# Row normalisation over four row buffers with its low-part subtractions shared between Vector and GpSimd, and one-hot gate work placed inside the first expert tiles

A Trainium2 kernel in raw Bass, reviewed for correctness before it was run.

## The reference

~~~python
import jax, jax.numpy as jnp
from jax import lax
import numpy as np
D_MODEL = 1024
BATCH = 1
SEQ = 1024
DEPTH = 1
RET_HEADS = 4
RET_DK = 128
RET_DV = 256
RET_CHUNK = 128
RET_QK = RET_HEADS * RET_DK
RET_V = RET_HEADS * RET_DV
ROPE_BASE = 10000.0
CONV_WIDTH = 1024
CONV_K = 3
IN_SPLITS = (RET_QK, RET_QK, RET_V, RET_V, CONV_WIDTH, CONV_WIDTH, CONV_WIDTH, D_MODEL, D_MODEL)
IN_WIDTH = 2 * RET_QK + 2 * RET_V + 3 * CONV_WIDTH + 2 * D_MODEL
PEER_HEADS = 8
PEER_NKEYS = 128
PEER_NEXPERTS = PEER_NKEYS * PEER_NKEYS
PEER_QDIM = 256
PEER_HALF = PEER_QDIM // 2
PEER_TOPK = 16
PEER_TOK_BLOCK = 128
PLE_DIM = 256
EPS = 1e-6
kernel_name = "hybrid_retention_shortconv_peer_block"
def rms_norm(x, g):
    xf = x.astype(jnp.float32)
    y = xf * lax.rsqrt(jnp.mean(xf * xf, axis=-1, keepdims=True) + EPS)
    return (y * g.astype(jnp.float32)).astype(x.dtype)
def rotary(x):
    s, half = x.shape[1], x.shape[-1] // 2
    inv = ROPE_BASE ** (-jnp.arange(half, dtype=jnp.float32) / half)
    ang = jnp.arange(s, dtype=jnp.float32)[:, None] * inv[None, :]
    cos = jnp.cos(ang)[None, :, None, :]
    sin = jnp.sin(ang)[None, :, None, :]
    x1, x2 = x[..., :half], x[..., half:]
    out = jnp.concatenate([x1 * cos - x2 * sin, x1 * sin + x2 * cos], axis=-1)
    return out.astype(x.dtype)
def chunkwise_retention(q, k, v):
    b, s, h, dk = q.shape
    dv = v.shape[-1]
    c = RET_CHUNK
    n = s // c
    log_gamma = jnp.log1p(-(2.0 ** (-5.0 - jnp.arange(h, dtype=jnp.float32))))
    pos = jnp.arange(c, dtype=jnp.float32)
    diff = pos[:, None] - pos[None, :]
    causal = diff >= 0
    decay = jnp.where(causal[None], jnp.exp(log_gamma[:, None, None] * jnp.where(causal, diff, 0.0)[None]), 0.0)
    xi = jnp.exp(log_gamma[:, None] * (pos[None, :] + 1.0))
    zeta = jnp.exp(log_gamma[:, None] * (c - 1.0 - pos[None, :]))
    chunk_decay = jnp.exp(log_gamma * c)
    qc = q.reshape(b, n, c, h, dk)
    kc = k.reshape(b, n, c, h, dk)
    vc = v.reshape(b, n, c, h, dv)
    scores = jnp.einsum('bnihd,bnjhd->bnhij', qc, kc).astype(jnp.float32) * decay[None, None]
    intra = jnp.einsum('bnhij,bnjhe->bnihe', scores, vc.astype(jnp.float32))
    kv = jnp.einsum('bnjhd,hj,bnjhe->bnhde', kc.astype(jnp.float32), zeta, vc.astype(jnp.float32))
    def step(state, kv_n):
        return state * chunk_decay[None, :, None, None] + kv_n, state
    init = jnp.zeros((b, h, dk, dv), jnp.float32)
    _, prev = lax.scan(step, init, jnp.moveaxis(kv, 1, 0))
    prev = jnp.moveaxis(prev, 0, 1)
    cross = jnp.einsum('bnihd,hi,bnhde->bnihe', qc.astype(jnp.float32), xi, prev)
    return (intra + cross).reshape(b, s, h, dv)
def head_group_norm(y):
    mu = jnp.mean(y, axis=-1, keepdims=True)
    yc = y - mu
    return yc * lax.rsqrt(jnp.mean(yc * yc, axis=-1, keepdims=True) + EPS)
def causal_short_conv(z, w, bias):
    width = z.shape[-1]
    y = lax.conv_general_dilated(z, w[:, None, :].astype(z.dtype), window_strides=(1,),
                                 padding=[(CONV_K - 1, 0)],
                                 dimension_numbers=('NWC', 'WIO', 'NWC'),
                                 feature_group_count=width)
    return y + bias.astype(z.dtype)
def peer_ffn(a, w_q, k1, k2, u, v):
    b, s, d = a.shape
    t = b * s
    af = a.reshape(t, d)
    q = (af @ w_q).reshape(t, PEER_HEADS, 2, PEER_HALF)
    s1 = jnp.einsum('thd,hnd->thn', q[:, :, 0], k1).astype(jnp.float32)
    s2 = jnp.einsum('thd,hnd->thn', q[:, :, 1], k2).astype(jnp.float32)
    v1, i1 = lax.top_k(s1, PEER_TOPK)
    v2, i2 = lax.top_k(s2, PEER_TOPK)
    cand_s = (v1[..., :, None] + v2[..., None, :]).reshape(t, PEER_HEADS, PEER_TOPK * PEER_TOPK)
    cand_i = (i1[..., :, None] * PEER_NKEYS + i2[..., None, :]).reshape(t, PEER_HEADS, PEER_TOPK * PEER_TOPK)
    top_s, top_pos = lax.top_k(cand_s, PEER_TOPK)
    idx = jnp.take_along_axis(cand_i, top_pos, axis=-1)
    gate = jax.nn.softmax(top_s, axis=-1)
    n_sel = PEER_HEADS * PEER_TOPK
    nb = t // PEER_TOK_BLOCK
    idx = idx.reshape(nb, PEER_TOK_BLOCK, n_sel)
    gate = gate.reshape(nb, PEER_TOK_BLOCK, n_sel)
    xb_all = af.reshape(nb, PEER_TOK_BLOCK, d)
    def block(args):
        xb, ib, gb = args
        ue = jnp.take(u, ib, axis=0)
        act = jax.nn.gelu(jnp.einsum('td,ted->te', xb, ue).astype(jnp.float32), approximate=False)
        ve = jnp.take(v, ib, axis=0)
        return jnp.einsum('te,ted->td', (gb * act).astype(xb.dtype), ve)
    out = lax.map(block, (xb_all, idx, gate))
    return out.reshape(b, s, d)
def setup_inputs(seed: int = 0) -> dict:
    key = jax.random.key(seed)
    ks = jax.random.split(key, 24)
    f32 = jnp.float32
    nrm = lambda k, shape, scale: jax.random.normal(k, shape, f32) * scale
    return {
        "x": nrm(ks[0], (BATCH, SEQ, D_MODEL), 1.0),
        "p": nrm(ks[1], (DEPTH, BATCH, SEQ, PLE_DIM), 1.0),
        "g_mix": 1.0 + nrm(ks[2], (DEPTH, D_MODEL), 0.01),
        "w_in": nrm(ks[3], (DEPTH, D_MODEL, IN_WIDTH), D_MODEL ** -0.5),
        "conv_w": nrm(ks[4], (DEPTH, CONV_K, CONV_WIDTH), CONV_K ** -0.5),
        "conv_b": nrm(ks[5], (DEPTH, CONV_WIDTH), 0.01),
        "w_ret_up": nrm(ks[6], (DEPTH, RET_V, D_MODEL), RET_V ** -0.5),
        "w_conv_up": nrm(ks[7], (DEPTH, CONV_WIDTH, D_MODEL), CONV_WIDTH ** -0.5),
        "w_out": nrm(ks[8], (DEPTH, D_MODEL, D_MODEL), D_MODEL ** -0.5),
        "g_ffn": 1.0 + nrm(ks[9], (DEPTH, D_MODEL), 0.01),
        "w_peer_q": nrm(ks[10], (DEPTH, D_MODEL, PEER_HEADS * PEER_QDIM), D_MODEL ** -0.5),
        "peer_k1": nrm(ks[11], (DEPTH, PEER_HEADS, PEER_NKEYS, PEER_HALF), PEER_HALF ** -0.5),
        "peer_k2": nrm(ks[12], (DEPTH, PEER_HEADS, PEER_NKEYS, PEER_HALF), PEER_HALF ** -0.5),
        "peer_u": nrm(ks[13], (DEPTH, PEER_NEXPERTS, D_MODEL), D_MODEL ** -0.5),
        "peer_v": nrm(ks[14], (DEPTH, PEER_NEXPERTS, D_MODEL), 0.5),
        "g_ple": 1.0 + nrm(ks[15], (DEPTH, D_MODEL), 0.01),
        "w_ple_proj": nrm(ks[16], (DEPTH, PLE_DIM, D_MODEL), PLE_DIM ** -0.5),
        "w_ple_gate": nrm(ks[17], (DEPTH, D_MODEL, D_MODEL), D_MODEL ** -0.5),
        "g_final": 1.0 + nrm(ks[18], (D_MODEL,), 0.01),
    }
def reference(x, p, g_mix, w_in, conv_w, conv_b, w_ret_up, w_conv_up, w_out, g_ffn,
              w_peer_q, peer_k1, peer_k2, peer_u, peer_v, g_ple, w_ple_proj, w_ple_gate, g_final):
    b, s, d = x.shape
    offsets = np.cumsum(IN_SPLITS)[:-1].tolist()
    h = x
    for i in range(DEPTH):
        a = rms_norm(h, g_mix[i])
        proj = a @ w_in[i]
        q, k, v, g_ret, cb, cc, ch, gate_r, gate_c = jnp.split(proj, offsets, axis=-1)
        q = rotary(q.reshape(b, s, RET_HEADS, RET_DK))
        k = rotary(k.reshape(b, s, RET_HEADS, RET_DK)) * (RET_DK ** -0.5)
        v = v.reshape(b, s, RET_HEADS, RET_DV)
        ret = head_group_norm(chunkwise_retention(q, k, v)).reshape(b, s, RET_V)
        ret = (jax.nn.silu(g_ret.astype(jnp.float32)) * ret).astype(x.dtype)
        y_ret = ret @ w_ret_up[i]
        z = causal_short_conv(cc * ch, conv_w[i], conv_b[i])
        y_conv = (cb * z) @ w_conv_up[i]
        merged = jax.nn.sigmoid(gate_r) * y_ret + jax.nn.sigmoid(gate_c) * y_conv
        h = h + merged @ w_out[i]
        h = h + peer_ffn(rms_norm(h, g_ffn[i]), w_peer_q[i], peer_k1[i], peer_k2[i], peer_u[i], peer_v[i])
        ple = p[i] @ w_ple_proj[i]
        h = h + jax.nn.sigmoid(rms_norm(h, g_ple[i]) @ w_ple_gate[i]) * ple
    return rms_norm(h, g_final)
_drawn_inputs = setup_inputs
def setup_inputs(seed=0):
    import zlib
    import numpy as np
    out = dict(_drawn_inputs(seed))
    spreads = {}
    factors = {'conv_b': 3.753, 'g_ffn': 2.716, 'g_ple': 8.0, 'g_final': 5.812}
    for name, (base, spread) in spreads.items():
        noise = np.random.default_rng([zlib.crc32(name.encode()), seed]).standard_normal(out[name].shape)
        drawn = base * np.exp(spread * noise) if base else spread * noise
        out[name] = __import__('jax').numpy.asarray(drawn.astype(out[name].dtype))
    for name, factor in factors.items():
        out[name] = (out[name] * factor).astype(out[name].dtype)
    return out
~~~

## The kernel before

This version passed the check below.

Parts that the change does not touch are left out, as marked.

~~~python
from contextlib import ExitStack
import numpy as np
import concourse.bass as bass
from concourse import mybir
F32 = mybir.dt.float32
F32R = mybir.dt.float32r
BF16 = mybir.dt.bfloat16
U32 = mybir.dt.uint32
ALU = mybir.AluOpType
ACT = mybir.ActivationFunctionType
AX_X = mybir.AxisListType.X
P = 128
D = 1024
T = 1024
DC = D // P
HALF = 512
HEADS, DK, DV = 4, 128, 256
CHUNK = 128
NCH = T // CHUNK
PH, NKEYS, TOPK = 8, 128, 16
TT = T // P
PLE = 256
EPS = 1e-6
LOWEST = -3.0e38
NE = NKEYS
R_PAIR = 0
M1_PAIR = R_PAIR + 3 * HEADS
C_PAIR = M1_PAIR + DC
M2_PAIR = C_PAIR + 3 * DC // 2
O_PAIR = M2_PAIR + DC
Q_PAIR = O_PAIR + DC // 2
A_PAIR = Q_PAIR + PH
P_PAIR = A_PAIR + NE // 2
B_PAIR = P_PAIR + 1
F_PAIR = B_PAIR + NE // 2
PAIRS = F_PAIR + DC // 2
P_MAIN = P_PAIR
F_MAIN = P_MAIN + DC // 2
F_TILE = 2 * B_PAIR
FIRST_QUARTERS = [(), (), (), (0,), (1, 2), (3, 4), (5,), (6,)]
SELECT_AT = 2
TB = 32
OH = 8
EG = 4
FIRST_HEAD = [("kT", 1), ("scores", 0), ("v0", 0), ("v1", 1), ("kv0", 0), ("kv1", 1)]
HEAD = [("o0", 0), ("o1", 1), ("mean", 0), ("kT", 1), ("scores", 0), ("var", 1), ("v0", 0),
        ("v1", 1), ("kv0", 0), ("kv1", 1)]
LAST = [("o0", 0), ("o1", 1), ("mean", 0), ("var", 1)]
# ... lines 49 to 67 left out
SCRATCH_R = (1 + 3 + 5 * (HEADS - 1) + 2, 3 + 5 * (HEADS - 1) + 2)
FILLED_R = sum(SCRATCH_R)
# ... lines 70 to 72 left out
FILLED_Q = FILLED_R + 1 + 2 * PH
def select_scratch(tt):
    return Scratch([("sel", 1)], FILLED_Q + tt, (0, SCRATCH_R[1] + PH + tt))
FILLED_A = FILLED_Q + TT
# ... lines 77 to 95 left out
def build(nc, x_t, p_t, stream, key_t, gains, conv_c, rope, head_c, shape_c, out_t,
          score_d, act_d, gate_d):
    with ExitStack() as ctx:
        def sem(name):
            return ctx.enter_context(nc.semaphore(name))
        def psum(name):
            return ctx.enter_context(nc.psum_tensor(name, [P, 2 * HALF], F32))
        base = (nc.sbuf_base + 31) // 32 * 32
        place = {"at": base}
        def put(name, shape, dt, at=None):
            size = int(np.prod(shape[1:])) * (2 if dt == BF16 else 4)
            size = (size + 31) // 32 * 32
# ... lines 108 to 143 left out
        lay = region(set2)
        mix_hi = lay("mix_hi", [P, DC, T], F32R)
        mix_lo = lay("mix_lo", [P, DC, T], F32R)
        lay = region(res0)
        res = lay("res", [P, DC, T], F32)
        lay = region(tmp0)
        sqb = lay("sqb", [P, 2, T], F32)
        nt0 = lay("nt0", [P, T], F32)
        nt1 = lay("nt1", [P, T], F32)
        nt2 = lay("nt2", [P, T], F32)
        lay = region(tmp0)
        sg = lay("sg", [P, T], F32)
        pbuf = lay("pbuf", [P, T + 2], F32)
        z = lay("z", [P, T], F32)
        lay = region(tmp0)
        p_hi = lay("p_hi", [P, 2, T], F32R)
# ... lines 160 to 228 left out
        sq_done = sem("sq_done")
        sq_added = sem("sq_added")
        std_done = sem("std_done")
        row_made = sem("row_made")
        row_hi = sem("row_hi")
        row_lo = sem("row_lo")
        dve_step = sem("dve_step")
        headc_in = sem("headc_in")
        kq_ready = sem("kq_ready")
        qxi_ready = sem("qxi_ready")
        states_ready = sem("states_ready")
        ysum_ready = sem("ysum_ready")
        centered = sem("centered")
# ... lines 242 to 284 left out
        def _(sp):
            def load(pair, s):
                sp.dma_start(raw[:, s, :], stream[bass.ds(2 * pair + s, 1)].rearrange("a p n -> p (a n)")) \
                    .then_inc(raw_in[s], 16)
            for c in range(DC):
                sp.dma_start(res[:, c, :], x_t[c * P:(c + 1) * P, :]).then_inc(x_in[c], 16)
            load(0, 0)
            sp.dma_start(gain[:, :, :], gains).then_inc(consts_in, 16)
            load(0, 1)
            sp.dma_start(ident[:, :], shape_c[0]).then_inc(consts_in, 16)
# ... lines 295 to 299 left out
            with sp.Fori(1, B_PAIR) as pair:
                for s in range(2):
                    sp.wait_ge(tile_split, 2 * pair + s - 1)
                    load(pair, s)
            for s in range(2):
                sp.wait_ge(tile_split, 2 * B_PAIR + s - 1)
                load(B_PAIR, s)
            with sp.Fori(1, NE // 2) as i:
# ... lines 308 to 313 left out
            with sp.Fori(1, DC // 2) as i:
                for s in range(2):
                    sp.wait_ge(tile_split, F_TILE + 2 * i + s - 1)
                    load(F_PAIR + i, s)
            for c in range(DC):
                sp.wait_ge(out_ready, c + 1)
                sp.dma_start(out_t[c * P:(c + 1) * P, :], res[:, c, :]).then_inc(out_st, 16)
            sp.wait_ge(out_st, 16 * DC)
        @block.gpsimd
        def _(pool):
            def split(pair, s, tile, peeled):
                pool.wait_ge(raw_in[s], 16 * pair + 16)
                if not peeled:
                    pool.wait_ge(tile_done, tile - 1)
                pool.sem_inc(passed_pool, 1)
                pool.tensor_copy(w_hi[:, s, :], raw[:, s, :]).then_inc(hi_made, 1)
                pool.wait_ge(hi_made, tile + 1)
                pool.tensor_tensor(w_lo[:, s, :], raw[:, s, :], w_hi[:, s, :].bitcast(F32), ALU.subtract) \
                    .then_inc(tile_split, 1)
            split(0, 0, 0, True)
            split(0, 1, 1, True)
            with pool.Fori(1, B_PAIR) as pair:
                for s in range(2):
                    split(pair, s, 2 * pair + s, False)
            pool.wait_ge(tile_done, 2 * A_PAIR + NE)
            with pool.Fori(0, NE // EG) as b:
                for k in range(EG):
                    s = k % 2
                    pool.wait_ge(raw_in[s], 16 * (B_PAIR + 2 * b + k // 2) + 16)
                    pool.wait_ge(b_filled, 16 * b + 8 * (k // 2) + 8)
                    pool.sem_inc(passed_pool, 1)
                    pool.tensor_copy(v_hi[:, k, :], raw[:, s, :]).then_inc(v_hi_made, 1)
                    pool.wait_ge(v_hi_made, EG * b + k + 1)
                    pool.tensor_tensor(v_lo[:, k, :], raw[:, s, :], v_hi[:, k, :].bitcast(F32), ALU.subtract) \
                        .then_inc(v_split, 1)
            with pool.Fori(0, DC // 2) as i:
                for s in range(2):
                    split(F_PAIR + i, s, F_TILE + 2 * i + s, False)
        @block.tensor
        def _(pe):
            def tile_mm(tile, use, s, rhs_hi, rhs_lo, ready=None):
                pe.wait_ge(tile_split, tile + 1)
                pe.wait_ge(main_drained[s], use + 1)
                for c in range(DC):
                    if ready is not None:
                        pe.wait_ge(row_lo, ready + c + 1)
                    for wt, rows in ((w_hi, rhs_hi), (w_hi, rhs_lo), (w_lo, rhs_hi)):
                        for half in range(2):
                            last = pe.matmul(main[s][:, half * HALF:(half + 1) * HALF],
                                             wt[:, s, c * P:(c + 1) * P],
                                             rows[:, c, half * HALF:(half + 1) * HALF],
                                             start=(c == 0 and wt is w_hi and rows is rhs_hi),
                                             stop=(c == DC - 1 and wt is w_lo))
# ... lines 367 to 399 left out
                for n in range(NCH):
                    last = pe.transpose(slot[:, n * P:(n + 1) * P], rows[:, n * P:(n + 1) * P], ident[:, :])
                last.then_inc(scr_filled, 1)
            def head(h, first=False):
                m = retention_scratch(h)
                tile, use = 6 * h, 3 * h
                tile_mm(tile, use, 0, a_hi, a_lo, ready=0 if first else None)
                if not first:
                    pe.wait_ge(states_ready, h)
                    pe.wait_ge(scr_drained[0], m.free("o0"))
                    out_part(m, h, 0)
                tile_mm(tile + 1, use, 1, a_hi, a_lo)
                if not first:
# ... lines 413 to 426 left out
                if not first:
                    pe.wait_ge(ysqsum_ready, h)
                    column_mean(m, "var", ones_v, nt2)
                pe.wait_ge(main_drained[0], use + 3)
                to_tokens(m, "v0", vrow)
                tile_mm(tile + 4, use + 2, 0, a_hi, a_lo)
                pe.wait_ge(main_drained[1], use + 3)
                to_tokens(m, "v1", vrow)
                tile_mm(tile + 5, use + 2, 1, a_hi, a_lo)
# ... lines 436 to 448 left out
            out_part(m, HEADS, 1)
            pe.wait_ge(ysum_ready, HEADS)
            column_mean(m, "mean", ones_v, nt2)
            tile_mm(2 * M1_PAIR, M1_PAIR, 0, a_hi, a_lo)
            pe.wait_ge(ysqsum_ready, HEADS)
            column_mean(m, "var", ones_v, nt2)
            tile_mm(2 * M1_PAIR + 1, M1_PAIR, 1, mix_hi, mix_lo, ready=DC)
            with pe.Fori(1, DC) as n:
                tile_mm(2 * (M1_PAIR + n), M1_PAIR + n, 0, a_hi, a_lo)
                tile_mm(2 * (M1_PAIR + n) + 1, M1_PAIR + n, 1, mix_hi, mix_lo)
            with pe.Fori(0, DC // 2) as i:
                for k in range(6):
                    pair = C_PAIR + 3 * i + k // 2
# ... lines 462 to 464 left out
            tile_mm(2 * M2_PAIR + 1, M2_PAIR, 1, mix_hi, mix_lo)
            with pe.Fori(1, DC) as n:
                tile_mm(2 * (M2_PAIR + n), M2_PAIR + n, 0, a_hi, a_lo)
                tile_mm(2 * (M2_PAIR + n) + 1, M2_PAIR + n, 1, mix_hi, mix_lo)
            with pe.Fori(0, DC // 2) as i:
                for s in range(2):
                    tile_mm(2 * (O_PAIR + i) + s, O_PAIR + i, s, a_hi, a_lo, ready=2 * DC if s == 0 else None)
            pe.wait_ge(sq_added, 2 * DC)
            column_mean(NORM1, "stat", ones_d, nt2)
            def key_scores(h, s):
                m = query_scratch(h)
                pe.wait_ge(main_drained[s], Q_PAIR + h + 2)
                slot = fill(m, f"s{s}")
                for t in range(TT):
                    last = pe.matmul(slot[:, t * P:(t + 1) * P], qrow[:, s, t * P:(t + 1) * P],
                                     keys[:, bass.ds(2 * h + s, 1), :].rearrange("p a n -> p (a n)"),
                                     start=True, stop=True)
                last.then_inc(scr_filled, 1)
            def queries(h, first=False):
                tile_mm(2 * (Q_PAIR + h), Q_PAIR + h, 0, mix_hi, mix_lo, ready=3 * DC if first else None)
                if not first:
                    key_scores(h - 1, 1)
                tile_mm(2 * (Q_PAIR + h) + 1, Q_PAIR + h, 1, mix_hi, mix_lo)
                key_scores(h, 0)
            pe.wait_ge(keys_in, 16)
            queries(0, True)
            with pe.Fori(1, PH) as h:
                queries(h)
            key_scores(PH - 1, 1)
            def quarter(m, sel=None):
                for w in range(2):
                    pe.wait_ge(oh_hi_ready, 2 * m + w + 2)
# ... lines 497 to 504 left out
                    last.then_inc(gates_filled, 1)
            def select(tt, first=False):
                m = select_scratch(tt)
                pe.wait_ge(picked_ready, tt + 1)
                if not first:
                    pe.wait_ge(gates_drained, 32 * tt)
                slot = fill(m, "sel")
                for k in range(3):
                    last = pe.transpose(slot[:, k * P:(k + 1) * P], picked[:, k, :], ident[:, :])
                last.then_inc(scr_filled, 1)
                return m
            def expert_tile(tt, i, q):
                pair = A_PAIR + 8 * tt + 2 * i + q // 2
                tile_mm(2 * pair + q % 2, pair, q % 2, mix_hi, mix_lo)
            pe.wait_ge(scr_drained[0], query_scratch(PH - 1).drained("s0"))
            for n, ms in enumerate(FIRST_QUARTERS):
                expert_tile(0, n // 4, n % 4)
                if n == SELECT_AT:
                    sel0 = select(0, True)
                for m in ms:
                    quarter(m, sel=sel0)
            with pe.Fori(2, 4) as i:
                for q in range(4):
# ... lines 528 to 536 left out
                        expert_tile(tt, i, q)
                        quarter(16 * tt + 4 * i + q - 1)
            for n in range(DC):
                s = n % 2
                if n % 4 == 0:
                    pe.wait_ge(tile_split, 2 * P_PAIR + n // 4 + 1)
                    pe.wait_ge(row_lo, 4 * DC + 2)
                pe.wait_ge(main_drained[s], P_MAIN + n // 2 + 1)
                for c in range(2):
                    col = (n % 4 * 2 + c) * P
                    for wt, rows in ((w_hi, p_hi), (w_hi, p_lo), (w_lo, p_hi)):
                        for half in range(2):
                            last = pe.matmul(main[s][:, half * HALF:(half + 1) * HALF],
                                             wt[:, n // 4, col:col + P], rows[:, c, half * HALF:(half + 1) * HALF],
                                             start=(c == 0 and wt is w_hi and rows is p_hi),
                                             stop=(c == 1 and wt is w_lo))
                last.then_inc(tile_done if n % 4 == 3 else ple_filled, 1)
                if n == 1:
                    quarter(NE - 1)
# ... lines 556 to 571 left out
            for s in range(2):
                pe.wait_ge(main_drained[s], F_MAIN + 1)
            pe.wait_ge(gates_drained, 2 + T // 4)
            pe.wait_ge(scr_drained[1], select_scratch(TT - 1).drained("sel"))
            with pe.Fori(0, NE // EG) as b:
                pairs_of_experts(b)
            pe.wait_ge(sq_added, 3 * DC)
            column_mean(NORM2, "stat", ones_d, nt2)
            with pe.Fori(0, DC // 2) as i:
                for s in range(2):
                    tile_mm(F_TILE + 2 * i + s, F_MAIN + i, s, a_hi, a_lo, ready=4 * DC + 2 if s == 0 else None)
            pe.wait_ge(sq_added, 4 * DC)
            column_mean(NORM3, "stat", ones_d, nt2)
        @block.scalar
        def _(act):
            def square(i, src, peeled=False):
                if not peeled:
                    act.wait_ge(sq_added, i - 1)
                act.activation(sqb[:, i % 2, :] if isinstance(i, int) else None, src, ACT.Square) \
                    .then_inc(sq_done, 1)
            def rough_rstd(slot, done, count):
                act.activation(nt0[:, :], slot[:, :], ACT.Ln, bias=eps_t[:, 0:1]).then_inc(done, 1)
                act.wait_ge(done, count + 1)
                act.activation(nt0[:, :], nt0[:, :], ACT.Exp, scale=-0.5).then_inc(done, 1)
            def norm_std(m, count):
                act.wait_ge(scr_filled, m.filled("stat"))
                rough_rstd(scr[0], std_done, 2 * count)
            def hi_rows(dst, first, n, src=None, made=None):
                for c in range(n):
                    act.wait_ge(row_made, first + c + 1)
                    act.copy(dst[:, c, :], sqb[:, c % 2, :] if src is None else src(c)).then_inc(row_hi, 1)
            act.sem_inc(act_st[0], 16)
            act.sem_inc(act_st[1], 16)
            act.sem_inc(gate_st, 16)
            act.sem_inc(score_st[0], 16)
            act.sem_inc(score_st[1], 16)
            act.wait_ge(ones_set, 3)
# ... lines 609 to 614 left out
            hi_rows(a_hi, 0, DC)
            def head(h, first=False, last=False):
                m = retention_scratch(h)
                if not first:
                    for e in range(2):
                        act.wait_ge(scr_filled, m.filled(f"o{e}"))
                        act.wait_ge(ret_ready, 2 * h - 1)
                        act.copy(y[:, e, :], scr[e][:, :]).then_inc(scr_drained[e], 1)
                if not last:
                    if not first:
# ... lines 625 to 628 left out
                    act.wait_ge(tile_done, 6 * h + 3)
                    act.copy(vrow[:, :], main[0][:, :]).then_inc(main_drained[0], 1)
                if not first:
                    for e in range(2):
                        act.wait_ge(centered, 2 * h - 1 + e)
                        act.activation(sqb[:, e, :], y[:, e, :], ACT.Square).then_inc(ysq_ready, 1)
                if not last:
                    act.wait_ge(scr_filled, m.filled("kT"))
# ... lines 637 to 642 left out
                if not last:
# ... lines 644 to 646 left out
                    act.wait_ge(tile_done, 6 * h + 4)
                    act.copy(vrow[:, :], main[1][:, :]).then_inc(main_drained[1], 1)
                    act.wait_ge(tile_done, 6 * h + 5)
                    if not first:
# ... lines 651 to 663 left out
            with act.Fori(0, DC) as n:
                act.wait_ge(tile_done, 2 * (M1_PAIR + n) + 1)
                act.wait_ge(merged_done, n + 1)
                act.activation(sg[:, :], main[0][:, :], ACT.Sigmoid).then_inc(main_drained[0], 1)
            with act.Fori(0, DC // 2) as i:
                for k in range(2):
                    pair = C_PAIR + 3 * i + (3 * k) // 2
                    s = k
                    act.wait_ge(tile_done, 2 * pair + s + 1)
                    act.wait_ge(merged_done, DC + 2 * i + k + 1)
                    act.copy(sg[:, :], main[s][:, :]).then_inc(main_drained[s], 1)
                    act.wait_ge(z_ready, 2 * i + k + 1)
                    act.copy(mix_hi[:, bass.ds(2 * i + k, 1), :].rearrange("p a t -> p (a t)"), z[:, :]) \
                        .then_inc(z_hi, 1)
            with act.Fori(0, DC) as n:
                act.wait_ge(tile_done, 2 * (M2_PAIR + n) + 1)
                act.wait_ge(merged_done, 2 * DC + n + 1)
                act.activation(sg[:, :], main[0][:, :], ACT.Sigmoid).then_inc(main_drained[0], 1)
            hi_rows(a_hi, 2 * DC, DC, src=lambda c: res[:, c, :])
            for c in range(DC):
                act.wait_ge(row_lo, 2 * DC + c + 1)
                act.dma_start(res[:, c, :], x_t[c * P:(c + 1) * P, :]).then_inc(x_in[c], 16)
            with act.Fori(0, DC // 2) as i:
                for s in range(2):
                    act.wait_ge(main_drained[s], O_PAIR + i + 2)
                    act.wait_ge(sq_added, DC + 2 * i + s - 1)
                    act.activation(sqb[:, s, :], res[:, bass.ds(2 * i + s, 1), :].rearrange("p a t -> p (a t)"),
                                   ACT.Square).then_inc(sq_done, 1)
            norm_std(NORM1, 1)
            act.dma_start(keys[:, :, :], key_t).then_inc(keys_in, 16)
            hi_rows(mix_hi, 3 * DC, DC)
            for c in range(2):
                act.wait_ge(row_lo, 4 * DC + c)
                act.dma_start(p_raw[:, :], p_t[c * P:(c + 1) * P, :]).then_inc(p_in, 16)
                act.wait_ge(p_in, 16 * c + 16)
                act.copy(p_hi[:, c, :], p_raw[:, :]).then_inc(row_hi, 1)
            def query(h, s):
                act.wait_ge(tile_done, 2 * (Q_PAIR + h) + s + 1)
                act.copy(qrow[:, s, :], main[s][:, :]).then_inc(main_drained[s], 1)
            def scores_out(h, s):
                m = query_scratch(h)
                act.wait_ge(scr_filled, m.filled(f"s{s}"))
                act.wait_ge(score_st[s], 16 * h + 16)
                act.wait_ge(head_ranked, h + 1)
                act.copy(stage[:, s, :], scr[s][:, :]).then_inc(scr_drained[s], 1)
                act.wait_ge(scr_drained[s], m.drained(f"s{s}"))
                act.dma_start(score_d[:, :, bass.ds(2 * h + s, 1), :].rearrange("t p a n -> p t (a n)"),
# ... lines 711 to 726 left out
            def load_scores(tt):
                act.wait_ge(head_ranked, PH * tt + 1)
                act.dma_start(scores[:, :, :], score_d[bass.ds(tt, 1)].rearrange("a p h n -> p (a h) n")) \
                    .then_inc(score_in, 16)
            def store_gates(m, block):
                act.wait_ge(gates_drained, 2 * m + 4)
                act.dma_start(gate_d[bass.ds(block, 1)].rearrange("a p e t -> p (a e t)"),
                              gbuf[:, :, :].rearrange("p e t -> p (e t)")).then_inc(gate_st, 16)
            def hi_of_gates(m, mq):
                for w in range(2):
                    act.wait_ge(hot_made, 2 * m + w + 1)
# ... lines 738 to 741 left out
                    ins.then_inc(oh_hi_ready, 1)
            def expert_tile(tt, i, q, quarters=None):
                pair = A_PAIR + 8 * tt + 2 * i + q // 2
                s = q % 2
                act.wait_ge(tile_done, 2 * pair + s + 1)
                act.wait_ge(act_st[s], 16 * (8 * tt + 2 * i + q // 2) + 16)
                act.activation(actb[:, s, :], main[s][:, :], ACT.Gelu).then_inc(main_drained[s], 1)
                act.wait_ge(main_drained[s], pair + 2)
                act.dma_start(act_d[bass.ds(16 * tt + 4 * i + q, 1)].rearrange("a p n -> p (a n)"),
                              actb[:, s, :]).then_inc(act_st[s], 16)
# ... lines 752 to 755 left out
                else:
                    for m in quarters:
                        if m % 4 == 3:
                            store_gates(m, m // 4)
                        hi_of_gates(m + 1, (m + 1) % 4)
            load_scores(1)
            for n, ms in enumerate(FIRST_QUARTERS):
                expert_tile(0, n // 4, n % 4, quarters=ms)
                if n == SELECT_AT:
                    hi_of_gates(0, 0)
            for q in range(4):
                expert_tile(0, 2, q)
            for q in range(4):
# ... lines 769 to 786 left out
            def ple_out(ns):
                for n in ns:
# ... lines 789 to 791 left out
                    else:
                        act.wait_ge(ple_filled, n - n // 4 + 1)
                    act.copy(ple[:, n, :], main[s][:, :]).then_inc(main_drained[s], 1)
            def load_act(b, k):
                act.dma_start(act_in_b[:, k, :], act_d[bass.ds(EG * b + k, 1)].rearrange("a p n -> p (a n)")) \
                    .then_inc(act_in[k], 16)
            def load_gates(b, blocks=slice(0, T // TB)):
                act.dma_start(gate_in[:, blocks, :, :].rearrange("p b e t -> p b (e t)"),
                              gate_d[blocks, :, bass.ds(EG * b, EG), :].rearrange("b p e t -> p b (e t)")) \
                    .then_inc(gate_ins, 16)
            act.copy(gate_in[:, T // TB - 1, :, :], gbuf[:, 0:EG, :]).then_inc(gate_ins, 16)
            for q in act_st:
                act.wait_ge(q, 16 + 16 * (NE // 2))
# ... lines 805 to 810 left out
            act.wait_ge(gate_st, 16 + 16 * (T // TB))
            def hi_of_round(b, last=False):
                for k in range(EG):
                    act.wait_ge(h32_ready, EG * b + k + 1)
                    act.wait_ge(b_filled, 16 * b + 8 * (k // 2) + 8)
                    act.copy(h_hi[:, k, :], act_in_b[:, k, :]).then_inc(hhi_ready, 1)
                    if last:
                        continue
# ... lines 819 to 833 left out
            with act.Fori(0, DC // 2) as i:
                for s in range(2):
                    act.wait_ge(tile_done, F_TILE + 2 * i + s + 1)
                    act.wait_ge(f_added, 2 * i + s + 1)
                    act.activation(fg[:, s, :], main[s][:, :], ACT.Sigmoid).then_inc(main_drained[s], 1)
# ... lines 839 to 844 left out
        def _(dve):
            steps = Steps(dve, dve_step)
            def add_square(i, first, s):
                dve.wait_ge(sq_done, i + 1)
                if first:
                    dve.tensor_copy(nt2[:, :], sqb[:, s, :]).then_inc(sq_added, 1)
                else:
                    dve.wait_ge(sq_added, i)
                    dve.tensor_tensor(nt2[:, :], nt2[:, :], sqb[:, s, :], ALU.add).then_inc(sq_added, 1)
            def newton(slot, rough, rough_done, drained, value):
                dve.wait_ge(rough, rough_done - 1)
                dve.tensor_scalar(nt1[:, :], slot[:, :], -0.5, -0.5 * EPS, ALU.mult, ALU.add).then_inc(drained, 1)
                dve.wait_ge(rough, rough_done)
                steps.then(dve.tensor_tensor(nt2[:, :], nt0[:, :], nt0[:, :], ALU.mult))
                dve.wait_ge(drained, value)
                steps.then(dve.tensor_tensor(nt2[:, :], nt2[:, :], nt1[:, :], ALU.mult))
                steps.then(dve.scalar_tensor_tensor(nt0[:, :], nt2[:, :], 1.5, nt0[:, :], ALU.add, ALU.mult))
            def norm_rstd(m, count):
                newton(scr[0], std_done, 2 * count + 2, scr_drained[0], m.drained("stat"))
            def norm_rows(first, which, dst_lo, dst_hi):
                def row(c):
                    if c >= 2:
                        dve.wait_ge(row_lo, first + c - 1)
                    dve.scalar_tensor_tensor(sqb[:, c % 2, :], res[:, c, :], gain[:, which, c:c + 1], nt0[:, :],
                                             ALU.mult, ALU.mult).then_inc(row_made, 1)
                row(0)
                for c in range(DC):
                    if c + 1 < DC:
                        row(c + 1)
                    dve.wait_ge(row_hi, first + c + 1)
                    dve.tensor_tensor(dst_lo[:, c, :], sqb[:, c % 2, :], dst_hi[:, c, :].bitcast(F32),
                                      ALU.subtract).then_inc(row_lo, 1)
            dve.memset(ones_d[:, :], 1.0 / D).then_inc(ones_set, 1)
            dve.memset(ones_v[:, :], 1.0 / DV).then_inc(ones_set, 1)
            dve.memset(eps_t[:, :], EPS).then_inc(ones_set, 1)
            dve.sem_inc(ret_ready, 1)
            dve.sem_inc(merged_done, 1)
            dve.sem_inc(z_used, 1)
            dve.sem_inc(oh_hi_ready, 1)
            dve.sem_inc(oh_lo_ready, 1)
            dve.sem_inc(head_ranked, 1)
            dve.sem_inc(f_added, 2)
            for c in range(DC):
                add_square(c, c == 0, c % 2)
            norm_rstd(Scratch([("stat", 0)], 0, (0, 0)), 0)
            dve.wait_ge(consts_in, 16 * 5)
            norm_rows(0, 0, a_lo, a_hi)
            dve.wait_ge(rope_in, 32)
            def rotary(dst, s):
                steps.mark(dve.tensor_tensor(dst[:, :], main[s][:, :], cos[:, :], ALU.mult))
                steps.mark(dve.tensor_copy(swapped[0:64, :], main[s][64:128, :]))
                dve.tensor_copy(swapped[64:128, :], main[s][0:64, :]).then_inc(main_drained[s], 1)
            def rotary_end(dst):
                steps.then(dve.tensor_tensor(swapped[:, :], swapped[:, :], sin[:, :], ALU.mult))
                dve.tensor_tensor(dst[:, :], dst[:, :], swapped[:, :], ALU.add).then_inc(kq_ready, 1)
            def head(h, first=False, last=False):
                m = retention_scratch(h)
                if not last:
# ... lines 903 to 912 left out
                if not first:
                    for e in range(2):
                        dve.wait_ge(scr_drained[e], m.drained(f"o{e}"))
                    dve.tensor_tensor(nt2[:, :], y[:, 0, :], y[:, 1, :], ALU.add).then_inc(ysum_ready, 1)
                    dve.wait_ge(scr_filled, m.filled("mean"))
                    for e in range(2):
                        dve.tensor_tensor(y[:, e, :], y[:, e, :], scr[0][:, :], ALU.subtract).then_inc(centered, 1)
                    dve.wait_ge(centered, 2 * h)
                    dve.sem_inc(scr_drained[0], 1)
# ... lines 922 to 931 left out
                if not first:
                    dve.wait_ge(ysq_ready, 2 * h)
                    dve.tensor_tensor(nt2[:, :], sqb[:, 0, :], sqb[:, 1, :], ALU.add).then_inc(ysqsum_ready, 1)
                    newton(scr[1], gstd_done, 2 * h, scr_drained[1], m.drained("var"))
                    for e in range(2):
# ... lines 937 to 971 left out
            def lo_of(first, dst_lo, dst_hi, src):
                for c in range(DC):
                    dve.wait_ge(row_hi, first + c + 1)
                    dve.tensor_tensor(dst_lo[:, c, :], src[:, c, :], dst_hi[:, c, :].bitcast(F32), ALU.subtract) \
                        .then_inc(row_lo, 1)
            dve.wait_ge(ret_ready, 2 * HEADS + 1)
            dve.sem_inc(row_made, DC)
            lo_of(DC, mix_lo, mix_hi, res)
            with dve.Fori(0, DC) as n:
                dve.wait_ge(main_drained[0], M1_PAIR + n + 2)
                dve.wait_ge(tile_done, 2 * (M1_PAIR + n) + 2)
                dve.tensor_tensor(res[:, bass.ds(n, 1), :].rearrange("p a t -> p (a t)"), main[1][:, :], sg[:, :],
                                  ALU.mult).then_inc(main_drained[1], 1)
                dve.wait_ge(main_drained[1], M1_PAIR + n + 2)
                dve.sem_inc(merged_done, 1)
            dve.memset(pbuf[:, 0:2], 0.0).then_inc(ones_set, 1)
            dve.wait_ge(ones_set, 4)
            with dve.Fori(0, DC // 2) as i:
                inside = steps.enter(i, 2 * 3)
                for k in range(2):
# ... lines 992 to 1014 left out
                    dve.tensor_tensor(mix_lo[:, bass.ds(j, 1), :].rearrange("p a t -> p (a t)"), z[:, :],
                                      mix_hi[:, bass.ds(j, 1), :].rearrange("p a t -> p (a t)").bitcast(F32),
                                      ALU.subtract).then_inc(z_used, 1)
                steps.leave(inside, DC // 2)
            with dve.Fori(0, DC) as n:
# ... lines 1020 to 1033 left out
            with dve.Fori(0, DC // 2) as i:
                for s in range(2):
                    r = res[:, bass.ds(2 * i + s, 1), :].rearrange("p a t -> p (a t)")
                    dve.wait_ge(tile_done, 2 * (O_PAIR + i) + s + 1)
                    dve.tensor_tensor(r, main[s][:, :], r, ALU.add).then_inc(main_drained[s], 1)
                    if s == 0:
                        dve.wait_ge(sq_done, DC + 2 * i + 1)
                        dve.wait_ge(sq_added, DC + 2 * i)
                    else:
                        dve.wait_ge(sq_done, DC + 2 * i + 2)
                        dve.wait_ge(sq_added, DC + 2 * i + 1)
                    dve.tensor_tensor(nt2[:, :], nt2[:, :], sqb[:, s, :], ALU.add).then_inc(sq_added, 1)
            norm_rstd(NORM1, 1)
            norm_rows(3 * DC, 1, mix_lo, mix_hi)
            for c in range(2):
                dve.wait_ge(row_hi, 4 * DC + c + 1)
                dve.tensor_tensor(p_lo[:, c, :], p_raw[:, :], p_hi[:, c, :].bitcast(F32), ALU.subtract) \
                    .then_inc(row_lo, 1)
            def settled():
                dve.wait_ge(dve_step, steps.n)
# ... lines 1054 to 1088 left out
            RANK = 18
# ... lines 1090 to 1116 left out
            PICK = 13
# ... lines 1118 to 1171 left out
            def nothing(q):
                pass
            def token_tile(tt, start=False):
                def first_heads(q):
                    if q == 1:
# ... lines 1177 to 1211 left out
            def lo_of_round(b, ks):
                for k in ks:
                    dve.wait_ge(hhi_ready, EG * b + k + 1)
                    dve.tensor_tensor(h_lo[:, k, :], act_in_b[:, k, :], h_hi[:, k, :].bitcast(F32), ALU.subtract) \
                        .then_inc(h_ready, 1)
            def sums(b, e, square_of=None):
                for dt in range(DC):
                    dve.wait_ge(b_filled, 16 + 16 * b + 8 * e + dt + 1)
# ... lines 1220 to 1230 left out
                sums(b, 1)
                lo_of_round(b + 1, (2, 3))
            sums(NE // EG - 1, 0)
            sums(NE // EG - 1, 1, square_of=lambda c: add_square(2 * DC + c, c == 0, c % 2))
            add_square(3 * DC - 1, False, 1)
            norm_rstd(NORM2, 2)
            norm_rows(4 * DC + 2, 2, a_lo, a_hi)
            steps.then(dve.memset(nt2[:, :], 0.0))
            with dve.Fori(0, DC // 2) as i:
                inside = steps.enter(i, 2)
                for s in range(2):
                    r = res[:, bass.ds(2 * i + s, 1), :].rearrange("p a t -> p (a t)")
                    pl = ple[:, bass.ds(2 * i + s, 1), :].rearrange("p a t -> p (a t)")
                    dve.wait_ge(main_drained[s], F_MAIN + i + 2)
                    steps.then(dve.tensor_tensor(fg[:, s, :], fg[:, s, :], pl, ALU.mult))
                    dve.tensor_tensor(r, r, fg[:, s, :], ALU.add).then_inc(f_added, 1)
                    dve.wait_ge(sq_done, 3 * DC + 2 * i + s + 1)
                    dve.wait_ge(sq_added, 3 * DC + 2 * i + s)
                    dve.tensor_tensor(nt2[:, :], nt2[:, :], sqb[:, s, :], ALU.add).then_inc(sq_added, 1)
                steps.leave(inside, DC // 2)
            norm_rstd(NORM3, 3)
# ... lines 1252 to 1277 left out
def kernel(x, p, g_mix, w_in, conv_w, conv_b, w_ret_up, w_conv_up, w_out, g_ffn, w_peer_q, peer_k1,
# ... lines 1279 to 1315 left out
    ins = [nc.dram_tensor(k, v.shape, F32, kind="ExternalInput").ap() for k, v in arrays.items()]
    out_t = nc.dram_tensor("out_t", (D, T), F32, kind="ExternalOutput").ap()
    score_d = nc.dram_tensor("score_d", (TT, P, 2 * PH, NKEYS), F32, kind="Internal").ap()
    act_d = nc.dram_tensor("act_d", (NE, P, T), F32, kind="Internal").ap()
    gate_d = nc.dram_tensor("gate_d", (T // TB, P, NKEYS, TB), F32, kind="Internal").ap()
# ... lines 1321 to 1324 left out
~~~

## The change

The three row-normalisation passes get four row buffers instead of two by laying `nt1` and `nt2` directly behind `sqb` in one tensor, `rowb`. The low parts of odd rows go to GpSimd and those of even rows stay on Vector; two new semaphores, `norm_lo`, replace `row_lo` for these rows. Two early gate quarters are also issued halfway through an expert tile on TensorE, with ScalarE preparing the next one-hots before that tile's Gelu, so that the gate chain fills time in which it used to wait.

~~~diff
--- before.py
+++ after.py
@@ -36,9 +36,9 @@
 PAIRS = F_PAIR + DC // 2
 P_MAIN = P_PAIR
 F_MAIN = P_MAIN + DC // 2
 F_TILE = 2 * B_PAIR
-FIRST_QUARTERS = [(), (), (), (0,), (1, 2), (3, 4), (5,), (6,)]
+FIRST_QUARTERS = [((), ()), ((), ()), ((), ()), ((), (0,)), ((1,), (2,)), ((3,), (4,)), ((), (5,)), ((), (6,))]
 SELECT_AT = 2
 TB = 32
 OH = 8
 EG = 4
@@ -146,12 +146,13 @@
         mix_lo = lay("mix_lo", [P, DC, T], F32R)
         lay = region(res0)
         res = lay("res", [P, DC, T], F32)
         lay = region(tmp0)
-        sqb = lay("sqb", [P, 2, T], F32)
         nt0 = lay("nt0", [P, T], F32)
-        nt1 = lay("nt1", [P, T], F32)
-        nt2 = lay("nt2", [P, T], F32)
+        rowb = lay("rowb", [P, 4, T], F32)
+        sqb = rowb[:, 0:2, :]
+        nt1 = rowb[:, 2, :]
+        nt2 = rowb[:, 3, :]
         lay = region(tmp0)
         sg = lay("sg", [P, T], F32)
         pbuf = lay("pbuf", [P, T + 2], F32)
         z = lay("z", [P, T], F32)
@@ -231,8 +232,9 @@
         std_done = sem("std_done")
         row_made = sem("row_made")
         row_hi = sem("row_hi")
         row_lo = sem("row_lo")
+        norm_lo = [sem("norm_lo_dve"), sem("norm_lo_pool")]
         dve_step = sem("dve_step")
         headc_in = sem("headc_in")
         kq_ready = sem("kq_ready")
         qxi_ready = sem("qxi_ready")
@@ -329,11 +331,21 @@
                 pool.tensor_copy(w_hi[:, s, :], raw[:, s, :]).then_inc(hi_made, 1)
                 pool.wait_ge(hi_made, tile + 1)
                 pool.tensor_tensor(w_lo[:, s, :], raw[:, s, :], w_hi[:, s, :].bitcast(F32), ALU.subtract) \
                     .then_inc(tile_split, 1)
+            def odd_rows(norm, first, dst_lo, dst_hi):
+                for c in range(1, DC, 2):
+                    pool.wait_ge(row_hi, first + c + 1)
+                    pool.tensor_tensor(dst_lo[:, c, :], rowb[:, c % 4, :], dst_hi[:, c, :].bitcast(F32),
+                                       ALU.subtract).then_inc(norm_lo[1], 1)
             split(0, 0, 0, True)
             split(0, 1, 1, True)
-            with pool.Fori(1, B_PAIR) as pair:
+            odd_rows(0, 0, a_lo, a_hi)
+            with pool.Fori(1, Q_PAIR + 1) as pair:
+                for s in range(2):
+                    split(pair, s, 2 * pair + s, False)
+            odd_rows(1, 3 * DC, mix_lo, mix_hi)
+            with pool.Fori(Q_PAIR + 1, B_PAIR) as pair:
                 for s in range(2):
                     split(pair, s, 2 * pair + s, False)
             pool.wait_ge(tile_done, 2 * A_PAIR + NE)
             with pool.Fori(0, NE // EG) as b:
@@ -345,19 +357,26 @@
                     pool.tensor_copy(v_hi[:, k, :], raw[:, s, :]).then_inc(v_hi_made, 1)
                     pool.wait_ge(v_hi_made, EG * b + k + 1)
                     pool.tensor_tensor(v_lo[:, k, :], raw[:, s, :], v_hi[:, k, :].bitcast(F32), ALU.subtract) \
                         .then_inc(v_split, 1)
-            with pool.Fori(0, DC // 2) as i:
+            for s in range(2):
+                split(F_PAIR, s, F_TILE + s, False)
+            odd_rows(2, 4 * DC + 2, a_lo, a_hi)
+            with pool.Fori(1, DC // 2) as i:
                 for s in range(2):
                     split(F_PAIR + i, s, F_TILE + 2 * i + s, False)
         @block.tensor
         def _(pe):
-            def tile_mm(tile, use, s, rhs_hi, rhs_lo, ready=None):
+            def tile_mm(tile, use, s, rhs_hi, rhs_lo, ready=None, norm=None, amid=None):
                 pe.wait_ge(tile_split, tile + 1)
                 pe.wait_ge(main_drained[s], use + 1)
                 for c in range(DC):
                     if ready is not None:
                         pe.wait_ge(row_lo, ready + c + 1)
+                    if norm is not None:
+                        pe.wait_ge(norm_lo[c % 2], 4 * norm + c // 2 + 1)
+                    if amid is not None and c == DC // 2:
+                        amid()
                     for wt, rows in ((w_hi, rhs_hi), (w_hi, rhs_lo), (w_lo, rhs_hi)):
                         for half in range(2):
                             last = pe.matmul(main[s][:, half * HALF:(half + 1) * HALF],
                                              wt[:, s, c * P:(c + 1) * P],
@@ -402,9 +421,9 @@
                 last.then_inc(scr_filled, 1)
             def head(h, first=False):
                 m = retention_scratch(h)
                 tile, use = 6 * h, 3 * h
-                tile_mm(tile, use, 0, a_hi, a_lo, ready=0 if first else None)
+                tile_mm(tile, use, 0, a_hi, a_lo, norm=0 if first else None)
                 if not first:
                     pe.wait_ge(states_ready, h)
                     pe.wait_ge(scr_drained[0], m.free("o0"))
                     out_part(m, h, 0)
@@ -451,9 +470,9 @@
             column_mean(m, "mean", ones_v, nt2)
             tile_mm(2 * M1_PAIR, M1_PAIR, 0, a_hi, a_lo)
             pe.wait_ge(ysqsum_ready, HEADS)
             column_mean(m, "var", ones_v, nt2)
-            tile_mm(2 * M1_PAIR + 1, M1_PAIR, 1, mix_hi, mix_lo, ready=DC)
+            tile_mm(2 * M1_PAIR + 1, M1_PAIR, 1, mix_hi, mix_lo, ready=0)
             with pe.Fori(1, DC) as n:
                 tile_mm(2 * (M1_PAIR + n), M1_PAIR + n, 0, a_hi, a_lo)
                 tile_mm(2 * (M1_PAIR + n) + 1, M1_PAIR + n, 1, mix_hi, mix_lo)
             with pe.Fori(0, DC // 2) as i:
@@ -467,9 +486,9 @@
                 tile_mm(2 * (M2_PAIR + n), M2_PAIR + n, 0, a_hi, a_lo)
                 tile_mm(2 * (M2_PAIR + n) + 1, M2_PAIR + n, 1, mix_hi, mix_lo)
             with pe.Fori(0, DC // 2) as i:
                 for s in range(2):
-                    tile_mm(2 * (O_PAIR + i) + s, O_PAIR + i, s, a_hi, a_lo, ready=2 * DC if s == 0 else None)
+                    tile_mm(2 * (O_PAIR + i) + s, O_PAIR + i, s, a_hi, a_lo, ready=DC if s == 0 else None)
             pe.wait_ge(sq_added, 2 * DC)
             column_mean(NORM1, "stat", ones_d, nt2)
             def key_scores(h, s):
                 m = query_scratch(h)
@@ -480,9 +499,9 @@
                                      keys[:, bass.ds(2 * h + s, 1), :].rearrange("p a n -> p (a n)"),
                                      start=True, stop=True)
                 last.then_inc(scr_filled, 1)
             def queries(h, first=False):
-                tile_mm(2 * (Q_PAIR + h), Q_PAIR + h, 0, mix_hi, mix_lo, ready=3 * DC if first else None)
+                tile_mm(2 * (Q_PAIR + h), Q_PAIR + h, 0, mix_hi, mix_lo, norm=1 if first else None)
                 if not first:
                     key_scores(h - 1, 1)
                 tile_mm(2 * (Q_PAIR + h) + 1, Q_PAIR + h, 1, mix_hi, mix_lo)
                 key_scores(h, 0)
@@ -512,14 +531,14 @@
                 for k in range(3):
                     last = pe.transpose(slot[:, k * P:(k + 1) * P], picked[:, k, :], ident[:, :])
                 last.then_inc(scr_filled, 1)
                 return m
-            def expert_tile(tt, i, q):
+            def expert_tile(tt, i, q, amid=None):
                 pair = A_PAIR + 8 * tt + 2 * i + q // 2
-                tile_mm(2 * pair + q % 2, pair, q % 2, mix_hi, mix_lo)
+                tile_mm(2 * pair + q % 2, pair, q % 2, mix_hi, mix_lo, amid=amid)
             pe.wait_ge(scr_drained[0], query_scratch(PH - 1).drained("s0"))
-            for n, ms in enumerate(FIRST_QUARTERS):
-                expert_tile(0, n // 4, n % 4)
+            for n, (amid, ms) in enumerate(FIRST_QUARTERS):
+                expert_tile(0, n // 4, n % 4, amid=lambda: [quarter(m) for m in amid])
                 if n == SELECT_AT:
                     sel0 = select(0, True)
                 for m in ms:
                     quarter(m, sel=sel0)
@@ -539,9 +558,9 @@
             for n in range(DC):
                 s = n % 2
                 if n % 4 == 0:
                     pe.wait_ge(tile_split, 2 * P_PAIR + n // 4 + 1)
-                    pe.wait_ge(row_lo, 4 * DC + 2)
+                    pe.wait_ge(row_lo, 2 * DC + 2)
                 pe.wait_ge(main_drained[s], P_MAIN + n // 2 + 1)
                 for c in range(2):
                     col = (n % 4 * 2 + c) * P
                     for wt, rows in ((w_hi, p_hi), (w_hi, p_lo), (w_lo, p_hi)):
@@ -578,9 +597,9 @@
             pe.wait_ge(sq_added, 3 * DC)
             column_mean(NORM2, "stat", ones_d, nt2)
             with pe.Fori(0, DC // 2) as i:
                 for s in range(2):
-                    tile_mm(F_TILE + 2 * i + s, F_MAIN + i, s, a_hi, a_lo, ready=4 * DC + 2 if s == 0 else None)
+                    tile_mm(F_TILE + 2 * i + s, F_MAIN + i, s, a_hi, a_lo, norm=2 if s == 0 else None)
             pe.wait_ge(sq_added, 4 * DC)
             column_mean(NORM3, "stat", ones_d, nt2)
         @block.scalar
         def _(act):
@@ -598,9 +617,9 @@
                 rough_rstd(scr[0], std_done, 2 * count)
             def hi_rows(dst, first, n, src=None, made=None):
                 for c in range(n):
                     act.wait_ge(row_made, first + c + 1)
-                    act.copy(dst[:, c, :], sqb[:, c % 2, :] if src is None else src(c)).then_inc(row_hi, 1)
+                    act.copy(dst[:, c, :], rowb[:, c % 4, :] if src is None else src(c)).then_inc(row_hi, 1)
             act.sem_inc(act_st[0], 16)
             act.sem_inc(act_st[1], 16)
             act.sem_inc(gate_st, 16)
             act.sem_inc(score_st[0], 16)
@@ -680,9 +699,9 @@
                 act.wait_ge(merged_done, 2 * DC + n + 1)
                 act.activation(sg[:, :], main[0][:, :], ACT.Sigmoid).then_inc(main_drained[0], 1)
             hi_rows(a_hi, 2 * DC, DC, src=lambda c: res[:, c, :])
             for c in range(DC):
-                act.wait_ge(row_lo, 2 * DC + c + 1)
+                act.wait_ge(row_lo, DC + c + 1)
                 act.dma_start(res[:, c, :], x_t[c * P:(c + 1) * P, :]).then_inc(x_in[c], 16)
             with act.Fori(0, DC // 2) as i:
                 for s in range(2):
                     act.wait_ge(main_drained[s], O_PAIR + i + 2)
@@ -692,9 +711,12 @@
             norm_std(NORM1, 1)
             act.dma_start(keys[:, :, :], key_t).then_inc(keys_in, 16)
             hi_rows(mix_hi, 3 * DC, DC)
             for c in range(2):
-                act.wait_ge(row_lo, 4 * DC + c)
+                if c == 0:
+                    for q in norm_lo:
+                        act.wait_ge(q, 4 * 2)
+                act.wait_ge(row_lo, 2 * DC + c)
                 act.dma_start(p_raw[:, :], p_t[c * P:(c + 1) * P, :]).then_inc(p_in, 16)
                 act.wait_ge(p_in, 16 * c + 16)
                 act.copy(p_hi[:, c, :], p_raw[:, :]).then_inc(row_hi, 1)
             def query(h, s):
@@ -758,9 +780,13 @@
                         if m % 4 == 3:
                             store_gates(m, m // 4)
                         hi_of_gates(m + 1, (m + 1) % 4)
             load_scores(1)
-            for n, ms in enumerate(FIRST_QUARTERS):
+            for n, (amid, ms) in enumerate(FIRST_QUARTERS):
+                for m in amid:
+                    if m % 4 == 3:
+                        store_gates(m, m // 4)
+                    hi_of_gates(m + 1, (m + 1) % 4)
                 expert_tile(0, n // 4, n % 4, quarters=ms)
                 if n == SELECT_AT:
                     hi_of_gates(0, 0)
             for q in range(4):
@@ -860,21 +886,26 @@
                 steps.then(dve.tensor_tensor(nt2[:, :], nt2[:, :], nt1[:, :], ALU.mult))
                 steps.then(dve.scalar_tensor_tensor(nt0[:, :], nt2[:, :], 1.5, nt0[:, :], ALU.add, ALU.mult))
             def norm_rstd(m, count):
                 newton(scr[0], std_done, 2 * count + 2, scr_drained[0], m.drained("stat"))
-            def norm_rows(first, which, dst_lo, dst_hi):
+            def norm_rows(norm, first, which, dst_lo, dst_hi):
                 def row(c):
-                    if c >= 2:
-                        dve.wait_ge(row_lo, first + c - 1)
-                    dve.scalar_tensor_tensor(sqb[:, c % 2, :], res[:, c, :], gain[:, which, c:c + 1], nt0[:, :],
+                    if c >= 4:
+                        dve.wait_ge(norm_lo[c % 2], 4 * norm + c // 2 - 1)
+                    dve.scalar_tensor_tensor(rowb[:, c % 4, :], res[:, c, :], gain[:, which, c:c + 1], nt0[:, :],
                                              ALU.mult, ALU.mult).then_inc(row_made, 1)
                 row(0)
-                for c in range(DC):
-                    if c + 1 < DC:
-                        row(c + 1)
+                row(1)
+                for c in range(0, DC, 2):
+                    if c + 2 < DC:
+                        row(c + 2)
                     dve.wait_ge(row_hi, first + c + 1)
-                    dve.tensor_tensor(dst_lo[:, c, :], sqb[:, c % 2, :], dst_hi[:, c, :].bitcast(F32),
-                                      ALU.subtract).then_inc(row_lo, 1)
+                    dve.tensor_tensor(dst_lo[:, c, :], rowb[:, c % 4, :], dst_hi[:, c, :].bitcast(F32),
+                                      ALU.subtract).then_inc(norm_lo[0], 1)
+                    if c + 3 < DC:
+                        row(c + 3)
+                dve.wait_ge(norm_lo[0], 4 * norm + 4)
+                dve.wait_ge(norm_lo[1], 4 * norm + 4)
             dve.memset(ones_d[:, :], 1.0 / D).then_inc(ones_set, 1)
             dve.memset(ones_v[:, :], 1.0 / DV).then_inc(ones_set, 1)
             dve.memset(eps_t[:, :], EPS).then_inc(ones_set, 1)
             dve.sem_inc(ret_ready, 1)
@@ -887,9 +918,9 @@
             for c in range(DC):
                 add_square(c, c == 0, c % 2)
             norm_rstd(Scratch([("stat", 0)], 0, (0, 0)), 0)
             dve.wait_ge(consts_in, 16 * 5)
-            norm_rows(0, 0, a_lo, a_hi)
+            norm_rows(0, 0, 0, a_lo, a_hi)
             dve.wait_ge(rope_in, 32)
             def rotary(dst, s):
                 steps.mark(dve.tensor_tensor(dst[:, :], main[s][:, :], cos[:, :], ALU.mult))
                 steps.mark(dve.tensor_copy(swapped[0:64, :], main[s][64:128, :]))
@@ -1043,9 +1074,9 @@
                         dve.wait_ge(sq_done, DC + 2 * i + 2)
                         dve.wait_ge(sq_added, DC + 2 * i + 1)
                     dve.tensor_tensor(nt2[:, :], nt2[:, :], sqb[:, s, :], ALU.add).then_inc(sq_added, 1)
             norm_rstd(NORM1, 1)
-            norm_rows(3 * DC, 1, mix_lo, mix_hi)
+            norm_rows(1, 3 * DC, 1, mix_lo, mix_hi)
             for c in range(2):
                 dve.wait_ge(row_hi, 4 * DC + c + 1)
                 dve.tensor_tensor(p_lo[:, c, :], p_raw[:, :], p_hi[:, c, :].bitcast(F32), ALU.subtract) \
                     .then_inc(row_lo, 1)
@@ -1233,9 +1264,9 @@
             sums(NE // EG - 1, 0)
             sums(NE // EG - 1, 1, square_of=lambda c: add_square(2 * DC + c, c == 0, c % 2))
             add_square(3 * DC - 1, False, 1)
             norm_rstd(NORM2, 2)
-            norm_rows(4 * DC + 2, 2, a_lo, a_hi)
+            norm_rows(2, 4 * DC + 2, 2, a_lo, a_hi)
             steps.then(dve.memset(nt2[:, :], 0.0))
             with dve.Fori(0, DC // 2) as i:
                 inside = steps.enter(i, 2)
                 for s in range(2):
~~~

## The check

The check is the build for the chip, then a run in the instruction-level simulator with its race detector on. The run must end, and the outputs must be finite and agree with the reference within bounds. The ways it can end:

A. it passes
B. a data race: two accesses to the same memory (SBUF, PSUM or DRAM) that nothing orders, a PSUM bank conflict among them
C. a semaphore race: a wait that different increments can meet, or an increment or clear that is not ordered with a wait and can change what the wait sees
D. deadlock or hang: instructions wait on each other for ever, whether the build finds the cycle, the simulator stops, or the run times out
E. NaN or inf turns up in an output or on the way
F. wrong values: finite, but they differ from the reference by more than the check allows
G. a read of memory that was never written or still holds another tile's data, or an access out of bounds
H. the build refuses the kernel: no space, an operand or instruction that the hardware rules do not allow, or a check of the builder such as low-precision accumulation
I. the chip stops the program with an error

## The review, before the run

**Row buffers (`rowb`).** Row c reuses the slot of row c-4. `row(c)` waits `norm_lo[c % 2] >= 4*norm + c//2 - 1`, so rows 4, 5, 6 and 7 need counts 1, 1, 2 and 2. Those are exactly the subtractions of rows 0, 1, 2 and 3. Each subtraction has waited on `row_hi`, so ScalarE's read of the slot is covered too. Rows are made in the order 0 to 7, which matches `row_made`.

**Aliasing with the Newton scratch.** Rows 2 and 3 overwrite `nt1` and `nt2`. Both are dead by then, because `newton` ends in `steps.then`. TensorE's read of `nt2` precedes `std_done`. The two waits closing `norm_rows` cover GpSimd's reads before `memset(nt2)`, the retention sums or `p_lo` write there.

**Moved addresses in tmp0.** `nt0` is now first, so `sg` lies over `nt0`.
- The first Sigmoid into `sg` has a `merged_done` wait that the initial increment already meets. However, ScalarE must make `mix_hi` before that loop, since trip 1 needs a product of `mix_hi`. Those copies wait for `dve.sem_inc(row_made, DC)`, which follows `ret_ready >= 2*HEADS+1`. All reads of `nt0` are therefore finished.
- `sqb` now covers `z`. Squares in the output stage wait on `main_drained`, which follows the second merge, and its `mix_lo` operand comes after the last read of `z`.
- `p_hi` and `p_raw` are written only after both `norm_lo` reach 8, so rows and `nt0` are free.
- The total size is unchanged.

**Counts.** `row_lo` now counts 8 (ret), 16 (merged) and 18 (p). The waits are `ready=0`, `ready=DC`, `DC+c+1`, `2*DC+c` and `2*DC+2`, all consistent. `row_hi` is not renumbered, and `odd_rows` starts at 0, 24 and 34 as Vector does. TensorE waits `4*norm + c//2 + 1` per parity, at most 12 over three passes. Each `norm_lo` has one incrementing engine.

**GpSimd order.** Tiles 0 and 1 are split before `odd_rows(0)`. The loop `Fori(1, Q_PAIR + 1)` also splits the first query pair. Its second tile needs only `tile_done >= 2*Q_PAIR`, which is the last output tile, so GpSimd reaches `odd_rows(1)` without needing a query matmul. The peeled `F_PAIR` split needs `tile_done >= F_TILE`, which the projection tiles supply. The ranges 1..44 and 45..116 cover every pair once.

**Quarters inside tiles.**
- The lambda is called in the same trip, so late binding of `amid` is harmless.
- Quarters 1 and 3 drop `sel=sel0`. The argument appears to add only a wait for the drained selection, and quarter 0 has already made that wait on the same queue.
- Gate matmuls go to the scratch PSUM tensors, so the open group in `main[s]` keeps its accumulate bits.
- ScalarE's order becomes hi2, gelu4, hi3, store3, hi4, gelu5, hi5.
- Quarter 1 needs hi1, issued after gelu3. Quarter 2 needs hi2, now issued before gelu4. Quarter 3 needs hi3, after gelu4 and before gelu5. Store 3 needs quarter 3 drained, and that quarter does not need gelu5. Tile 5 needs only gelu3. There is no cycle.

**Operands and numerics.** GpSimd already subtracts into F32R for `w_lo`, and `rowb` is SBUF. The arithmetic is the same. `sqb`, `nt1` and `nt2` become views that are sliced again, as the DRAM views already are.

**Least trusted.** The tmp0 overlays and any use of `row_lo` in the omitted lines deserve the least trust. A neighbour placed by old offsets would race, and an old count would hang. Nothing visible suggests either.

A 86%, B 4%, C 2%, D 4%, E 0.5%, F 1%, G 0.5%, H 1.5%, I 0.5%.
Forecast: A.

## The result

The version passed the check.

## Which parts matter

Each of these was run through the same check:

- the change without its part at lines 864 to 1237 (from `def norm_rows(first, which, dst_lo, dst_hi):`) of the kernel before: failed with a data race ("RaceCondition: Single-core race (core 0) / WRITE(a_lo_61) without proper synchronization with prior op WRITE(a_lo_61) which is Pool instruction #10, but this WRITE is only synchronized with Pool instructions through #4. / Prior Instruction I-262 :  PL TensorTensor wait:S[row_hi]>=2 out=[dt.float32r@a_lo_61_set+1024:[[8192, 128], [1, 1024]]] in=[dt.float32@rowb_66_set+1024:[[4096, 128], [1, 1024]], dt.float32@a_hi_60_set+1024:[[8192, 128], [1, 1024]]] op=AluOpType.subtract  update:S[norm_lo_pool]++1")

## Why

**Who writes which low row.** The new `norm_rows` subtracts only for `c in range(0, DC, 2)`, while GpSimd's `odd_rows` takes `range(1, DC, 2)`. One run decides this place. With the old `norm_rows` kept, Vector still subtracted every row, and the detector stopped on two unordered writes of `a_lo`. The prior one was GpSimd's subtraction of row 1 (`wait:S[row_hi]>=2`, `rowb` at element 1024). In neither version of `norm_rows` does a wait order a Vector subtraction of a row with GpSimd's subtraction of the same row, so safety there rests on the even and odd split.

**Reuse of the four slots.** Row c overwrites the slot of row c-4 after `dve.wait_ge(norm_lo[c % 2], 4 * norm + c // 2 - 1)`. In the first pass, rows 4 to 7 need counts 1, 1, 2, 2, which are the subtractions of rows 0 to 3. Each subtraction waited on `row_hi`, so ScalarE's copy out of the slot is covered too. With a threshold one lower, row 5 could overwrite row 1 while GpSimd reads it (not run).

**End of a pass.** Row 7 lies in slot 3, which is `nt2`, and GpSimd reads it. The closing `dve.wait_ge(norm_lo[1], 4 * norm + 4)` keeps the later `memset(nt2[:, :], 0.0)` behind that read. ScalarE's wait for 8 on both semaphores puts the `p_raw` load and the `p_hi` copy behind all low-part reads of the second pass. Waiting on the Vector semaphore alone would leave GpSimd's read of row 7 unordered with the `memset` (not run). `p_hi` lies over `nt0` and slot 0, which GpSimd's subtractions do not read; the place of `p_raw` is left out above.

**GpSimd's program order.** The code places `odd_rows(1, ...)` after `Fori(1, Q_PAIR + 1)`. The last split there is tile `2*Q_PAIR + 1`, and it waits for `tile_done >= 2*Q_PAIR`, which the last output tile gives. One pair more before `odd_rows` would make GpSimd wait for the first query tile, while TensorE stood inside that tile waiting on `norm_lo[1]`: a deadlock (not run). The peeled `F_PAIR` split and the two peeled first tiles follow the same rule.

**Overlays in tmp0.** With 4096-byte rows and 32-byte rounding, `sg` now covers `nt0`. `pbuf`, with its size rounded up, covers `sqb[:, 0, :]` and the first 32 bytes of `sqb[:, 1, :]`. `z` covers the rest of `sqb` and the first 32 bytes of `nt1`. The first Sigmoid's `merged_done` wait is met by the initial increment and so does not order it after the reads of `nt0`. What protects `nt0` is that ScalarE must make `mix_hi` before that loop, behind `ret_ready >= 2*HEADS+1`. Those ScalarE lines are left out above; the clean run supports the inference.

**Renumbered `row_lo`.** It now ends at 8, 16 and 18. The waits `ready=0`, `ready=DC`, `DC + c + 1`, `2 * DC + c` and `2 * DC + 2` match. A leftover `4 * DC + 2` would ask for 34 and never be met (not run).

**Quarters inside a tile.** Quarter 3 stands in the middle of tile 5. ScalarE's `hi_of_gates` for it runs after the Gelu of tile 4 and before that of tile 5. Had it come after tile 5's Gelu, TensorE would wait on `oh_hi_ready` inside the tile while that Gelu waited for the tile to end (not run). The Trainium skill's page "PSUM — Partial Sum Buffer" says an opening matmul clears the accumulate bits of its whole 2 KiB bank on the quadrants it writes, so quarters must not target the open `main[s]`. Their targets are left out above; the passing comparison agrees with separate banks.

**Not settled.** Only one part was left out and run. The overlays, the moved quarters and the counts were each tested only by the full version passing.

## On a chip

The Trainium skill's page "SBUF — State Buffer" says a Vector instruction with two SBUF inputs and a GpSimd instruction that reads SBUF take an exclusive lock, so the even and odd subtractions may block each other. That costs time and not values, and the simulator pass does not show how much of the intended overlap a chip would keep.

## The review in hindsight

The forecast was right. The deciding steps were the slot count ("rows 4, 5, 6 and 7 need counts 1, 1, 2 and 2"), the closing waits before `nt2` is used again, and the finding that GpSimd "reaches `odd_rows(1)` without needing a query matmul". The deduction that `mix_hi` must be made before the Sigmoid loop closed the overlay of `sg` on `nt0`, where the visible `merged_done` wait is met from the start.

Two small gaps remain. "`sqb` now covers `z`" leaves out `pbuf`, which now lies over `sqb[:, 0, :]`, and the 32 bytes of `z` inside `nt1`. The same `main_drained` wait covers Vector's use of `pbuf`, since it follows the second merge on Vector, but the review did not say so. The review also did not state that the even and odd split is what keeps the two engines from writing the same low row unordered, and that is what the run with the old `norm_rows` broke.

## What to carry to other kernels

When a row loop is shared between two engines, check that each destination row has exactly one writer, because the order between the engines may rest on that split alone; the run that kept the old Vector loop raced in its first pass. Then count slot reuse per engine and per semaphore, and look for waits at the end of the pass covering the other engine's last reads. For work inserted into a strict engine queue, check that nothing in front of it needs a result that the inserted work must first produce.
